# Even heads: transposing the value strip from PSUM into `vk` on VectorE instead of by an SBUF copy, TensorE transposes and a second copy

A Trainium2 kernel in raw Bass, reviewed for correctness before it was run.

## The reference

~~~python
import jax, jax.numpy as jnp
from jax import lax
import numpy as np
D_MODEL = 2048
BATCH = 1
SEQ = 128
DEPTH = 2
DEC_BATCH = 1
DEC_SEQ = 256
PAST_LEN = 128
GRID_W = 64
EXPAND = 2
E_MIX = EXPAND * D_MODEL
E_A = E_MIX // 2
E_B = E_MIX - E_A
HEAD_DIM = 128
N_HEADS_A = E_A // HEAD_DIM
NA_ROWS = 8
NA_COLS = 16
NA_QB = 16
NA_KS = NA_QB + NA_COLS
SHORT_CONV = 3
E_C = E_MIX
CONF_CONV = 31
N_EVEN = (DEPTH + 1) // 2
N_ODD = DEPTH // 2
ALPHA = (2.0 * DEPTH) ** 0.25
BETA = (8.0 * DEPTH) ** -0.25
LN_EPS = 1e-5
NEG_BIG = -1e30
kernel_name = "hybrid_natten_shortconv_conformer_dit_step"
def layernorm(x, g, b):
    xf = x.astype(jnp.float32)
    mu = jnp.mean(xf, axis=-1, keepdims=True)
    var = jnp.mean(jnp.square(xf - mu), axis=-1, keepdims=True)
    y = (xf - mu) * lax.rsqrt(var + LN_EPS)
    return (y * g.astype(jnp.float32) + b.astype(jnp.float32)).astype(x.dtype)
def dwconv(x, w):
    k = w.shape[0]
    return lax.conv_general_dilated(
        x, w[:, None, :].astype(x.dtype), window_strides=(1,),
        padding=[(k // 2, k // 2)], dimension_numbers=("NWC", "WIO", "NWC"),
        feature_group_count=x.shape[-1])
def adaln(cond, w_ada, b_ada):
    m = jax.nn.silu(cond) @ w_ada + b_ada
    shift, scale, gate = jnp.split(m, 3, axis=-1)
    return shift, scale, gate
def even_projections(h, w_in):
    return jnp.split(h @ w_in, 8, axis=-1)
def heads(t):
    b, s, _ = t.shape
    return t.reshape(b, s, N_HEADS_A, HEAD_DIM)
def short_conv_branch(bg, cg, xin, gb, conv_w):
    return jax.nn.silu(gb) * bg * dwconv(cg * xin, conv_w)
def context_attention(q, k, v):
    s = jnp.einsum("bqhd,bkhd->bhqk", q, k).astype(jnp.float32) * (HEAD_DIM ** -0.5)
    p = jax.nn.softmax(s, axis=-1).astype(v.dtype)
    o = jnp.einsum("bhqk,bkhd->bqhd", p, v)
    return o.reshape(q.shape[0], q.shape[1], E_A)
def neighbourhood_attention(q, k, v, k_ctx, v_ctx, rpb):
    bsz, t = q.shape[0], q.shape[1]
    rows = t // GRID_W
    kh = min(NA_ROWS, rows)
    ncb = GRID_W // NA_QB
    qg = q.reshape(bsz, rows, ncb, NA_QB, N_HEADS_A, HEAD_DIM)
    kg = k.reshape(bsz, rows, GRID_W, N_HEADS_A, HEAD_DIM)
    vg = v.reshape(bsz, rows, GRID_W, N_HEADS_A, HEAD_DIM)
    r = jnp.arange(rows)
    start_r = jnp.clip(r - kh // 2, 0, rows - kh)
    row_idx = start_r[:, None] + jnp.arange(kh)[None, :]
    c0 = jnp.arange(ncb) * NA_QB
    s_col = jnp.clip(c0 - NA_COLS // 2, 0, GRID_W - NA_KS)
    col_idx = s_col[:, None] + jnp.arange(NA_KS)[None, :]
    kw = kg[:, row_idx[:, :, None, None], col_idx[None, None, :, :]]
    vw = vg[:, row_idx[:, :, None, None], col_idx[None, None, :, :]]
    q_col = c0[:, None] + jnp.arange(NA_QB)[None, :]
    start_c = jnp.clip(q_col - NA_COLS // 2, 0, GRID_W - NA_COLS)
    kc = col_idx[:, None, :]
    valid = (kc >= start_c[:, :, None]) & (kc < start_c[:, :, None] + NA_COLS)
    dr_i = (row_idx - r[:, None]) + (NA_ROWS - 1)
    dc_i = jnp.clip(kc - q_col[:, :, None] + (NA_COLS - 1), 0, 2 * NA_COLS - 2)
    bias = rpb[:, dr_i[:, None, None, :, None], dc_i[None, :, :, None, :]]
    scale = HEAD_DIM ** -0.5
    s_win = jnp.einsum("brnqhd,brinjhd->bhrnqij", qg, kw).astype(jnp.float32) * scale
    s_win = s_win + bias.astype(jnp.float32)[None]
    s_win = jnp.where(valid[:, :, None, :], s_win, NEG_BIG)
    nwin = kh * NA_KS
    s_win = s_win.reshape(s_win.shape[:5] + (nwin,))
    s_ctx = jnp.einsum("brnqhd,blhd->bhrnql", qg, k_ctx).astype(jnp.float32) * scale
    p = jax.nn.softmax(jnp.concatenate([s_win, s_ctx], axis=-1), axis=-1).astype(v.dtype)
    p_win = p[..., :nwin].reshape(p.shape[:5] + (kh, NA_KS))
    p_ctx = p[..., nwin:]
    o = (jnp.einsum("bhrnqij,brinjhd->brnqhd", p_win, vw)
         + jnp.einsum("bhrnql,blhd->brnqhd", p_ctx, v_ctx))
    return o.reshape(bsz, t, E_A)
def even_context(h, w_in, conv_w, w_out):
    q, k, v, ga, bg, cg, xin, gb = even_projections(h, w_in)
    q, k, v = heads(q), heads(k), heads(v)
    o_a = context_attention(q, k, v) * jax.nn.silu(ga)
    o_b = short_conv_branch(bg, cg, xin, gb, conv_w)
    out = jnp.concatenate([o_a, o_b], axis=-1) @ w_out
    return out, k, v
def even_latent(h, k_ctx, v_ctx, w_in, conv_w, rpb, w_out):
    q, k, v, ga, bg, cg, xin, gb = even_projections(h, w_in)
    o_a = neighbourhood_attention(heads(q), heads(k), heads(v), k_ctx, v_ctx, rpb) * jax.nn.silu(ga)
    o_b = short_conv_branch(bg, cg, xin, gb, conv_w)
    return jnp.concatenate([o_a, o_b], axis=-1) @ w_out
def odd_mixer(h, w_in, conv_w, conv_b, ln_g, ln_b, w_out):
    a, b, g = jnp.split(h @ w_in, 3, axis=-1)
    u = a * jax.nn.sigmoid(b)
    u = dwconv(u, conv_w) + conv_b
    u = jax.nn.silu(layernorm(u, ln_g, ln_b))
    return (u * jax.nn.silu(g)) @ w_out
def setup_inputs(seed: int = 0) -> dict:
    key = jax.random.key(seed)
    ks = jax.random.split(key, 24)
    f32 = jnp.float32
    nrm = lambda k, s: jax.random.normal(k, s, f32)
    return {
        "x_prompt": nrm(ks[0], (BATCH, SEQ, D_MODEL)),
        "x_sample": nrm(ks[1], (DEC_BATCH, DEC_SEQ, D_MODEL)),
        "cache_k": nrm(ks[2], (DEC_BATCH, N_EVEN, PAST_LEN, N_HEADS_A, HEAD_DIM)),
        "cache_v": nrm(ks[3], (DEC_BATCH, N_EVEN, PAST_LEN, N_HEADS_A, HEAD_DIM)),
        "c": nrm(ks[4], (DEC_BATCH, D_MODEL)),
        "c_ctx": nrm(ks[5], (D_MODEL,)),
        "w_ada": nrm(ks[6], (DEPTH, D_MODEL, 3 * D_MODEL)) * D_MODEL ** -0.5,
        "b_ada": nrm(ks[7], (DEPTH, 3 * D_MODEL)) * 0.01,
        "ln_g": 1.0 + 0.01 * nrm(ks[8], (DEPTH, D_MODEL)),
        "ln_b": 0.01 * nrm(ks[9], (DEPTH, D_MODEL)),
        "w_in_even": nrm(ks[10], (N_EVEN, D_MODEL, 4 * E_A + 4 * E_B)) * D_MODEL ** -0.5,
        "conv_short_w": nrm(ks[11], (N_EVEN, SHORT_CONV, E_B)) * SHORT_CONV ** -0.5,
        "rpb": 0.02 * nrm(ks[12], (N_EVEN, N_HEADS_A, 2 * NA_ROWS - 1, 2 * NA_COLS - 1)),
        "w_out_even": nrm(ks[13], (N_EVEN, E_MIX, D_MODEL)) * (E_MIX ** -0.5) * BETA,
        "w_in_odd": nrm(ks[14], (N_ODD, D_MODEL, 3 * E_C)) * D_MODEL ** -0.5,
        "conv_conf_w": nrm(ks[15], (N_ODD, CONF_CONV, E_C)) * CONF_CONV ** -0.5,
        "conv_conf_b": 0.01 * nrm(ks[16], (N_ODD, E_C)),
        "ln_conf_g": 1.0 + 0.01 * nrm(ks[17], (N_ODD, E_C)),
        "ln_conf_b": 0.01 * nrm(ks[18], (N_ODD, E_C)),
        "w_out_odd": nrm(ks[19], (N_ODD, E_C, D_MODEL)) * (E_C ** -0.5) * BETA,
    }
def reference(x_prompt, x_sample, cache_k, cache_v, c, c_ctx, w_ada, b_ada, ln_g, ln_b,
              w_in_even, conv_short_w, rpb, w_out_even, w_in_odd, conv_conf_w, conv_conf_b,
              ln_conf_g, ln_conf_b, w_out_odd):
    y_p = x_prompt
    y_s = x_sample
    ks_new, vs_new = [], []
    for l in range(DEPTH):
        sh_c, sc_c, gt_c = adaln(c_ctx, w_ada[l], b_ada[l])
        sh_s, sc_s, gt_s = adaln(c, w_ada[l], b_ada[l])
        sh_s, sc_s, gt_s = sh_s[:, None, :], sc_s[:, None, :], gt_s[:, None, :]
        h_p = y_p * (1.0 + sc_c) + sh_c
        h_s = y_s * (1.0 + sc_s) + sh_s
        if l % 2 == 0:
            e = l // 2
            o_p, k_p, v_p = even_context(h_p, w_in_even[e], conv_short_w[e], w_out_even[e])
            o_s = even_latent(h_s, cache_k[:, e], cache_v[:, e], w_in_even[e], conv_short_w[e],
                              rpb[e], w_out_even[e])
            ks_new.append(k_p)
            vs_new.append(v_p)
        else:
            o = l // 2
            o_p = odd_mixer(h_p, w_in_odd[o], conv_conf_w[o], conv_conf_b[o], ln_conf_g[o],
                            ln_conf_b[o], w_out_odd[o])
            o_s = odd_mixer(h_s, w_in_odd[o], conv_conf_w[o], conv_conf_b[o], ln_conf_g[o],
                            ln_conf_b[o], w_out_odd[o])
        y_p = layernorm(ALPHA * y_p + gt_c * o_p, ln_g[l], ln_b[l])
        y_s = layernorm(ALPHA * y_s + gt_s * o_s, ln_g[l], ln_b[l])
    new_k = jnp.stack(ks_new, axis=1)
    new_v = jnp.stack(vs_new, axis=1)
    return (y_p, y_s, new_k, new_v)
_drawn_inputs = setup_inputs
def setup_inputs(seed=0):
    import zlib
    import numpy as np
    out = dict(_drawn_inputs(seed))
    spreads = {}
    factors = {'cache_k': 4.48,
     'cache_v': 4.059,
     'b_ada': 5.251,
     'ln_g': 12.908,
     'ln_b': 12.911,
     'rpb': 200.0,
     'conv_conf_b': 23.292,
     'ln_conf_g': 200.0,
     'ln_conf_b': 200.0}
    for name, (base, spread) in spreads.items():
        noise = np.random.default_rng([zlib.crc32(name.encode()), seed]).standard_normal(out[name].shape)
        drawn = base * np.exp(spread * noise) if base else spread * noise
        out[name] = __import__('jax').numpy.asarray(drawn.astype(out[name].dtype))
    for name, factor in factors.items():
        out[name] = (out[name] * factor).astype(out[name].dtype)
    return out
~~~

## The kernel before

This version passed the check below.

Parts that the change does not touch are left out, as marked.

~~~python
from contextlib import ExitStack
import concourse.bass as bass
from concourse import mybir
ALU = mybir.AluOpType
ACT = mybir.ActivationFunctionType
AX_X = mybir.AxisListType.X
F32 = mybir.dt.float32
F32R = mybir.dt.float32r
ds = bass.ds
P = 128
D = 2048
KD = D // P
TC, TL = 128, 256
T = TC + TL
E_MIX = 4096
KE = E_MIX // P
HEADS = 16
GRID_W = 64
ROWS = TL // GRID_W
NA_ROWS, NA_COLS = 8, 16
N_DR = 2 * ROWS - 1
SKEW_W = 2 * GRID_W
RPB_R, RPB_C = 2 * NA_ROWS - 1, 2 * NA_COLS - 1
SCALE = float(P) ** -0.5
TAPS = 31
HALO = TAPS // 2
ALPHA = 4.0 ** 0.25
LN_EPS = 1e-5
SLAB_K = 8
RING = 4
SCRATCH = 22 * 1024 + 512
PARAMS = {}
# ... lines 33 to 37 left out
N_PARAMS = _at
class Phase:
# ... lines 40 to 61 left out
    def a(self, i, k):
        return self.a0 + k + i * self.na
    def used(self, i, s):
        return self.w(i, self.weights.index((s, self.parts - 1))) + 1 + RING
    def bank(self, i, s):
# ... lines 67 to 75 left out
CHUNK = 4 * P
PARTS = 8
GROUPS = KD // 4
MAPS = [(j, a, q) for j in range(GROUPS) for a in range(2) for q in range(PARTS)]
MAP_RING = 10
PAIRS = [[(0, 0), (1, 0)], [(2, 0), (3, 0)], [(0, 1), (1, 1)], [(2, 1), (3, 1)]]
PAIRS += [[(4, 0), (4, 1)], [(5, 0), (5, 1)], [(6, 0), (7, 0)], [(6, 1), (7, 1)]]
BESIDE = [0, 2, 2, 2, 2, 0, 0, 0]
# ... lines 84 to 89 left out
AHEAD = 6
FIRST_PAIRS = [[(0, 0), (1, 0)], [(2, 0), (3, 0)], [(4, 0), (5, 0)], [(0, 1), (1, 1)], [(2, 1), (3, 1)], [(4, 1), (5, 1)]]
FIRST_PAIRS += PAIRS[6:]
FIRST = Phase(None, 1, [("w", s, q) for pair in FIRST_PAIRS for s, q in pair])
FIRST_SLOTS = list(range(AHEAD)) * 2 + list(range(RING))
EVEN = Phase(FIRST, HEADS, _order, first=1)
TOP_FREE = EVEN.w(HEADS - 1, 2 * 7 - 1) + 1 + RING
LOAD_WITH_MAPS = {15: (0, 1), 17: (2,), 19: (3,), 23: (4,), 25: (5,), 41: (6,), 43: (7,), 45: (8,), 49: (9,), 55: (10,),
                  59: (11,)}
X_WITH_MAPS = {11 + 16 * j: j for j in range(GROUPS)}
RAW_IN_START = 12
OUT_SLABS = [("w", s, q) for q in range(4) for s in range(4)]
LATE_CHUNK = HEADS - 1
# ... lines 103 to 106 left out
WITH_GATE = (1, 2, 4, 5, 7)
# ... lines 108 to 113 left out
RAMP = [(k, t) for t in range(6) for k in range(3)] + [(0, 6), (0, 7)] + [(k, t) for t in (6, 7) for k in (1, 2)]
# ... lines 115 to 121 left out
ODD_TAIL = len(_order)
# ... lines 123 to 126 left out
ODD = Phase(OUT0, 1, _order)
ODD_STRIP = {name: s for s, name in enumerate(ODD_STRIPS)}
ODD_LAST = [ODD.weights.index((s, 1)) for s in range(ODD.nstrips)]
PAIRS_ODD = ODD.nw // 2
NORM_FROM = ODD_TAIL // 2 + 5
NORM = {NORM_FROM + n: range(4 * n, 4 * n + 4) for n in range(KE // 4)}
SPLIT = {PAIRS_ODD - 2 + n: range(4 * n, 4 * n + 4) for n in range(KE // 4)}
# ... lines 134 to 136 left out
EVEN_SECTIONS = [2, 1, 0, 3, 5, 6, 4, 7]
V_, K_, Q_, GA_, CG_, XIN_, BG_, GB_ = range(8)
ADDED = {}
# ... lines 140 to 142 left out
POOLED = KD - 1
CALLS = (POOLED, KE - 2, POOLED)
BEFORE = (0, KD, KD + KE)
CLEARED = (1, 2 + POOLED, 3 + POOLED + KE - 2)
CENTERED_BY_DVE = (0, 2, 4, 6, 8, 10)
CENTERED_BY_POOL = tuple(t for t in range(KD) if t not in CENTERED_BY_DVE)
CENTERED_EARLY = (0, 2)
AFFINE_BY_DVE = (6, 11, 15)
AFFINE_BY_ACT = tuple(t for t in range(KD) if t not in AFFINE_BY_DVE)
# ... lines 152 to 164 left out
def program(nc, xT, w_ada, w_in_even, w_out_even, w_in_odd, w_out_odd, params, conf_w, rpb,
            cache_k, cache_v, mask, ident, yT, new_k, new_v):
    ctx = ExitStack()
    with ctx:
        sb = lambda name, shape, dt=F32: nc.alloc_sbuf_tensor(name, [P] + shape, dt)
        sem = lambda name: ctx.enter_context(nc.semaphore(name))
# ... lines 171 to 196 left out
        mod_next = sb("mod_next", [2, KD, 2])
        eyes = sb("eye", [P + 2])
        eye, pick = eyes[:, 0:P], eyes[:, P:P + 2]
        ones = sb("ones", [P])
        at, _ = arena("blocks", 4 * T * 4)
# ... lines 202 to 207 left out
        w_hi[RING] = placed("w_hi_sums", [SLAB_K, P], F32R, below)
        w_lo[RING] = placed("w_lo_sums", [SLAB_K, P], F32R, below + SLAB_K * P * 4)
        total = placed("total", [T], F32, at)
        rstd = placed("rstd", [T], F32, at + T * 4)
        square = [placed(f"square{e}", [T], F32, at + (2 + e) * T * 4) for e in range(2)]
        mean_col, square_col, var_col, rstd_col = (rstd[:, 4 * n:4 * n + 3] for n in range(4))
        part = placed("part", [2, CHUNK], F32, at)
        at, _ = arena("mixer_scratch", SCRATCH)
        base = at
        def scratch(name, shape):
            nonlocal at
            n = 4
            for k in shape:
                n *= k
            t = placed(name, shape, F32, at)
            at += -(-n // 32) * 32
            assert at <= base + SCRATCH
            return t
        vT, kT, qT = (scratch(n, [T]) for n in ("vT", "kT", "qT"))
        vk = scratch("vk", [3, P])
        kcT = scratch("kcT", [P])
        cv = scratch("cv", [P])
        prob = scratch("prob", [7 * P])
        probT = scratch("probT", [7, P])
        bias = scratch("bias", [2, TL])
        msk = scratch("msk", [2, TL])
        cx = scratch("cx", [T + 3])
        sgb = scratch("sgb", [T])
        stat = scratch("stat", [4, 3])
        at = base
        cw = scratch("cw", [KE, TAPS])
        PADW = T + 3 * HALO
        up = [scratch(f"up{e}", [PADW]) for e in range(2)]
        sig = [scratch(f"sig{e}", [T]) for e in range(2)]
        sg = [scratch(f"sg{e}", [T]) for e in range(2)]
        part_late = placed("part_late", [2, CHUNK], F32, at)
        lg = [scratch(f"lg{e}", [T]) for e in range(4)]
        at = base
        rows = scratch("rows", [2, CHUNK])
        bank = [nc.alloc_psum_tensor(f"bank{b}", [P, 512], F32) for b in range(8)]
        STRIP = bank[0:4]
        B_V, B_S0, B_S1, B_MISC = 4, 5, 6, 7
        acc = [bank[b][:, 0:PADW - 2 * HALO] for b in (B_V, B_MISC)]
        mean_bank, rstd_bank = bank[B_V][:, 0:T], bank[B_MISC][:, 0:T]
        made = [bank[b][:, 0:T] for b in (B_V, B_MISC, 3)]
        skew = nc.dram_tensor("skew", (HEADS, N_DR, GRID_W, SKEW_W), F32, kind="Internal").ap()
        gates = nc.dram_tensor("gates", (KE, P, T), F32, kind="Internal").ap()
        window = skew.rearrange("h r q c -> h r (q c)")[:, :, GRID_W - 1:GRID_W - 1 + GRID_W * (SKEW_W - 1)]\
            .rearrange("h r (q c) -> h q r c", q=GRID_W)[:, :, :, 0:GRID_W]
        def slot_of(ph, k):
            return FIRST_SLOTS[k] if ph is FIRST and k < FIRST.nw else ph.w(0, k) % RING
        def strip_of(ph, s):
            return bank[{CG_: B_V, XIN_: B_MISC}[s]] if ph is FIRST and s in (CG_, XIN_) else STRIP[s % RING]
        def par_of(name):
            a, b = PARAMS[name]
# ... lines 263 to 266 left out
        map_used = sem("map_used")
        hi_ready = sem("hi_ready")
        lo_ready = [sem("lo_ready_even"), sem("lo_ready_odd")]
        slab_used = sem("slab_used")
        ada_used = sem("ada_used")
        bank_free = [sem(f"bank_free{s}") for s in range(RING)]
        x_landed = [sem(f"x_landed{j}") for j in range(GROUPS)]
        eye_landed, params_landed = sem("eye_landed"), sem("params_landed")
        cond_cleared = sem("cond_cleared")
        conf_w_landed = sem("conf_w_landed")
        cond_ready = sem("cond_ready")
        rows_out, turned, mod_ready = sem("rows_out"), sem("turned"), sem("mod_ready")
        gates_stored, gates_landed = [sem(f"gates_stored{e}") for e in range(2)], [sem(f"gates_landed{e}") for e in range(4)]
        consts_ready = sem("consts_ready")
        dve_step = sem("dve_step")
        full_ready, top_ready = sem("full_ready"), sem("top_ready")
        h_ready = sem("h_ready")
        part_turned, part_summed = sem("part_turned"), sem("part_summed")
        att_T, att_S, att_PT, att_O = (sem(n) for n in ("att_T", "att_S", "att_PT", "att_O"))
        vk_ready, max_ready, exp_ready, recip_ready, p_ready, pt_ready = (
            sem(n) for n in ("vk_ready", "max_ready", "exp_ready", "recip_ready", "p_ready", "pt_ready"))
        head_done = sem("head_done")
        skewed, bias_landed, cache_landed, bias_ready = (
            sem(n) for n in ("skewed", "bias_landed", "cache_landed", "bias_ready"))
        affine_done = sem("affine_done")
        kv_stored, kt_free, y_stored = sem("kv_stored"), sem("kt_free"), sem("y_stored")
        osplit_top, osplit_ready = sem("osplit_top"), sem("osplit_ready")
        z_added, z_ready, x_scaled, total_ready = (sem(n) for n in ("z_added", "z_ready", "x_scaled", "total_ready"))
        pool_centered = sem("pool_centered")
        mean_done, centered, squared, square_used, scaled, x_ready = (
            sem(n) for n in ("mean_done", "centered", "squared", "square_used", "scaled", "x_ready"))
        u_ready, pivot_ready, pivot_applied, energy_ready = (
            sem(n) for n in ("u_ready", "pivot_ready", "pivot_applied", "energy_ready"))
        mean_taken, mean_known, context_ready = sem("mean_taken"), sem("mean_known"), sem("context_ready")
        inv_var_ready, rstd_ready = sem("inv_var_ready"), sem("rstd_ready")
        sums_ready, mean_col_ready, mean_spread, rstd_spread = (
            sem(n) for n in ("sums_ready", "mean_col_ready", "mean_spread", "rstd_spread"))
        un_ready, us_ready, mixed_ready = (sem(n) for n in ("un_ready", "us_ready", "mixed_ready"))
        def evicted(eng, ph, i, s):
            b, value = ph.bank(i, s)
            eng.wait_ge(bank_free[b], value + 1)
        def low_half(eng, ph, i, k):
            slot, _ = ph.raw(i, "w", k)
# ... lines 310 to 315 left out
        def _(sp):
            sp.dma_start(par[:], params).then_inc(params_landed, 16)
            sp.dma_start(eyes[:], ident).then_inc(eye_landed, 16)
            for e in range(2):
                sp.sem_inc(lo_ready[e], RING // 2)
            sp.sem_inc(ada_used, RING)
            def load(ph, i, r, src):
                slot = (ph.raw0 + r) % RING
# ... lines 324 to 327 left out
                else:
                    sp.wait_ge(ada_used, ph.a(i, k) + 1 + RING)
                sp.sem_inc(slots_found, 1)
                sp.dma_start(raw_flat[slot][:, 0:src.shape[1]], src).then_inc(raw_landed[slot], 16)
            def slab_of(ph, r, slabs, strip):
# ... lines 333 to 347 left out
            for n in range(len(MAPS)):
# ... lines 349 to 352 left out
                for r in LOAD_WITH_MAPS.get(n, ()):
                    load_even(0, r, FIRST)
            for r in range(RAW_IN_START, FIRST.nraw):
                load_even(0, r, FIRST)
            with sp.Fori(1, EVEN.bodies) as i:
                for r in range(EVEN.nraw):
# ... lines 359 to 382 left out
        def _(pe):
            for b in range(RING):
                pe.sem_inc(bank_free[b], 1)
            pe.sem_inc(mod_ready, 1)
            def slab(ph, i, k, hi, lo, blocks_ready=None, t0=0, t1=SLAB_K):
                s, q = ph.weights[k]
                b, value = ph.bank(i, s)
                out = (strip_of(ph, s) if ph is FIRST else STRIP[b])[:, 0:T]
                slot = slot_of(ph, k)
                odd, ready = ph.low(i, k)
                if t0 == 0:
                    if q == 0 and not (ph is FIRST and s in (CG_, XIN_)):
                        pe.wait_ge(bank_free[b], value)
                    pe.wait_ge(lo_ready[odd], ready)
                for t in range(t0, t1):
# ... lines 398 to 404 left out
                if t1 == SLAB_K:
                    mm.then_inc(slab_used, 1)
            def map_slots(j, a, q):
                if q == 0 and (j or a):
# ... lines 409 to 427 left out
            def ahead(k, t0, t1):
                slab(FIRST, 0, k, h_hi, h_lo, (h_ready, 0), t0, t1)
            for j in range(GROUPS):
                for a in range(2):
# ... lines 432 to 445 left out
            pe.wait_ge(h_ready, KD)
            pe.sem_inc(head_done, 1)
            def turn_partials(i):
                pe.wait_ge(ada_used, EVEN.a(i, PARTS - 1) + 1 + RING)
                for n in range(8):
                    ins = pe.transpose(bank[B_S0 + n // 4][:, n % 4 * P:(n % 4 + 1) * P],
                                       part[:, n % 2, n // 2 * P:(n // 2 + 1) * P], eye)
                ins.then_inc(part_turned, 1)
            def turn_late():
                pe.wait_ge(ada_used, OUT0.a(OUT0.bodies - 1, 3) + 1 + RING)
                for n in range(8):
                    ins = pe.transpose(bank[(B_V, B_MISC)[n // 4]][:, n % 4 * P:(n % 4 + 1) * P],
                                       part_late[:, n % 2, n // 2 * P:(n // 2 + 1) * P], eye)
                ins.then_inc(part_turned, 1)
            def even_head(i, first):
                def strip(s):
                    k = EVEN.weights.index((s, 0))
                    slab(EVEN, i, k, h_hi, h_lo)
                    slab(EVEN, i, k + 1, h_hi, h_lo)
                if first:
                    slab(FIRST, 0, 2 * BG_, h_hi, h_lo, None, 0, SLAB_K // 2)
                    evicted(pe, FIRST, 0, CG_)
                else:
                    for k in range(8):
                        slab(EVEN, i, k, h_hi, h_lo)
                    strip(CG_)
                evicted(pe, EVEN, i, V_)
                evicted(pe, EVEN, i, K_)
                pe.wait_ge(head_done, i + 1)
                for j in range(3):
                    ins = pe.transpose(bank[B_V][:, j * P:(j + 1) * P], vT[:, j * P:(j + 1) * P], eye)
                ins.then_inc(att_T, 1)
                if first:
                    slab(FIRST, 0, 2 * BG_, h_hi, h_lo, None, SLAB_K // 2, SLAB_K)
                    evicted(pe, FIRST, 0, XIN_)
                else:
                    slab(EVEN, i, 2 * XIN_, h_hi, h_lo)
                    turn_partials(i)
                    slab(EVEN, i, 2 * XIN_ + 1, h_hi, h_lo)
                evicted(pe, EVEN, i, Q_)
                pe.wait_ge(cache_landed, 32 * i + 32)
                if not first:
                    pe.wait_ge(part_summed, 2 * i)
                for qt, b in ((0, B_S0), (1, B_S1)):
                    q_tile = qT[:, TC + qt * P:TC + (qt + 1) * P]
                    pe.matmul(bank[b][:, 0:TL], q_tile, kT[:, TC:T], start=True, stop=True)
                    pe.matmul(bank[b][:, TL:TL + P], q_tile, kcT[:], start=True, stop=True)
                pe.matmul(bank[B_MISC][:, 0:P], qT[:, 0:TC], kT[:, 0:TC], start=True, stop=True).then_inc(att_S, 1)
                for k in range(2 * BG_ + first, 2 * BG_ + 3):
                    slab(EVEN, i, k, h_hi, h_lo)
                pe.wait_ge(p_ready, i + 1)
                for j in range(3):
                    for qt in range(2):
                        n = 2 * j + qt
                        pe.transpose(bank[B_S0 + n // 4][:, n % 4 * P:(n % 4 + 1) * P],
                                     prob[:, qt * 3 * P + j * P:qt * 3 * P + (j + 1) * P], eye)
                pe.transpose(bank[B_S1][:, 2 * P:3 * P], prob[:, 6 * P:7 * P], eye).then_inc(att_PT, 1)
                slab(EVEN, i, 2 * BG_ + 3, h_hi, h_lo)
                pe.wait_ge(pt_ready, 2 * i + 2)
                pe.wait_ge(vk_ready, i + 1)
                pe.matmul(bank[B_V][:, 0:TC], vk[:, 0, :], probT[:, 6, :], start=True, stop=True)
                for j, v in enumerate((vk[:, 1, :], vk[:, 2, :], cv[:])):
                    mm = pe.matmul(bank[B_V][:, TC:T], v, probT[:, 2 * j:2 * j + 2, :].rearrange("p a b -> p (a b)"),
                                   start=(j == 0), stop=(j == 2))
                mm.then_inc(att_O, 1)
            even_head(0, True)
            with pe.Fori(1, EVEN.bodies) as i:
# ... lines 513 to 530 left out
            def spread(b, column):
                for n in range(T // P):
                    ins = pe.transpose(bank[b][:, n * P:(n + 1) * P], column[:, n:n + 1].to_broadcast([P, P]), eye)
                return ins
            def token_moments(call, src, count):
# ... lines 536 to 566 left out
            HIGH_FIRST = 3
            for t in range(HIGH_FIRST):
                pe.wait_ge(top_ready, KD + t + 1)
                for k in range(3):
                    if not t:
                        odd, ready = ODD.low(0, k)
                        pe.wait_ge(bank_free[ODD.bank(0, k)[0]], ODD.bank(0, k)[1])
                        pe.wait_ge(lo_ready[odd], ready)
                    slot, out = ODD.w(0, k) % RING, STRIP[ODD.bank(0, k)[0]][:, 0:T]
                    pe.matmul(out, w_hi[slot][:, t, :], h_hi[:, t, :], start=(t == 0), stop=False)
                    pe.matmul(out, w_lo[slot][:, t, :], h_hi[:, t, :], start=False, stop=False)
                pe.wait_ge(h_ready, KD + t + 1)
                for k in range(3):
                    slot, out = ODD.w(0, k) % RING, STRIP[ODD.bank(0, k)[0]][:, 0:T]
                    pe.matmul(out, w_hi[slot][:, t, :], h_lo[:, t, :], start=False, stop=False)
            for k, t in RAMP[3 * HIGH_FIRST:]:
# ... lines 583 to 593 left out
        def _(act):
            act.sem_inc(slab_used, RING)
            def split_high(ph, i, pair):
                for k in (2 * pair, 2 * pair + 1):
                    high_half(ph, i, k)
            def high_half(ph, i, k):
                slot, turn = ph.raw(i, "w", k)
                mine = slot_of(ph, k)
                act.wait_ge(raw_landed[slot], 16 * (turn + 1))
                if ph is not FIRST or k >= FIRST.nw:
                    act.wait_ge(slab_used, ph.w(i, k) + 1)
                elif k >= AHEAD:
                    act.wait_ge(slab_used, RING + k - AHEAD + 1)
                act.activation(w_hi[mine][:], raw[slot][:], ACT.Copy).then_inc(hi_ready, 1)
            act.wait_ge(params_landed, 16)
            act.wait_ge(cond_cleared, 1)
            act.activation(cond[:, :, 0:2], par_of("cond").rearrange("p (t c) -> p t c", c=2),
                           ACT.Silu).then_inc(cond_ready, 1)
            for t in range(KD):
                act.wait_ge(full_ready, t + 1)
                act.activation(h_hi[:, t, :], full[t % 2][:], ACT.Copy).then_inc(top_ready, 1)
                for k in {3: range(0, 6), 7: range(6, 9), 11: range(9, 12)}.get(t, ()):
                    high_half(FIRST, 0, k)
            def last_gate(i):
                act.wait_ge(slab_used, EVEN.used(i, GB_))
                act.activation(sgb[:], STRIP[GB_ % RING][:, 0:T], ACT.Silu).then_inc(bank_free[GB_ % RING], 1)
            def even_head(i, first):
                ph = FIRST if first else EVEN
                def strip_out(s, to, func):
                    act.wait_ge(slab_used, ph.used(i, s))
                    act.activation(to, strip_of(ph, s)[:, 0:T], func).then_inc(bank_free[s % RING], 1)
                if first:
                    high_half(FIRST, 0, 12)
                else:
                    last_gate(i - 1)
                    split_high(EVEN, i, 1)
                    split_high(EVEN, i, 2)
                    split_high(EVEN, i, 3)
                strip_out(V_, vT[:], ACT.Copy)
                if first:
                    high_half(FIRST, 0, 13)
                act.wait_ge(kt_free, i + 1)
                strip_out(K_, kT[:], ACT.Copy)
                if not first:
                    split_high(EVEN, i, 4)
                strip_out(Q_, qT[:], ACT.Copy)
                strip_out(GA_, o[:, ds(i, 1), :], ACT.Silu)
                if not first:
                    split_high(EVEN, i, 5)
                strip_out(CG_, o[:, ds(i + HEADS, 1), :], ACT.Copy)
                if first:
                    split_high(FIRST, 0, 7)
                act.wait_ge(att_T, i + 1)
                act.wait_ge(kt_free, i + 1)
                act.activation(vk[:].rearrange("p a b -> p (a b)"), bank[B_V][:, 0:3 * P], ACT.Copy).then_inc(vk_ready, 1)
                if not first:
                    split_high(EVEN, i, 6)
                    split_high(EVEN, i, 7)
                act.wait_ge(max_ready, i + 1)
                for n, (a, b) in enumerate(((0, 3), (3, 6), (6, 7))):
                    p = prob[:, a * P:b * P]
                    act.activation(p, p, ACT.Exp, bias=stat[:, 0, n:n + 1],
                                   accum_out=stat[:, 1, n:n + 1]).then_inc(exp_ready, 1)
                act.wait_ge(recip_ready, i + 1)
                for n, (a, b) in enumerate(((0, 3), (3, 6), (6, 7))):
                    p = prob[:, a * P:b * P]
                    ins = act.activation(p, p, ACT.Copy, scale=stat[:, 3, n:n + 1])
                ins.then_inc(p_ready, 1)
                split_high(FIRST if first else EVEN, i, 8)
                act.wait_ge(att_PT, i + 1)
                act.activation(probT[:, 0:4, :].rearrange("p a b -> p (a b)"), bank[B_S0][:], ACT.Copy)\
                   .then_inc(pt_ready, 1)
                act.activation(probT[:, 4:7, :], bank[B_S1][:, 0:3 * P].rearrange("p (a b) -> p a b", a=3),
                               ACT.Copy).then_inc(pt_ready, 1)
            even_head(0, True)
            with act.Fori(1, EVEN.bodies) as i:
                even_head(i, False)
            act.wait_ge(slab_used, TOP_FREE)
            act.wait_ge(head_done, HEADS // 2 + 1)
            for k in range(4):
                act.activation(o_hi[:, k, :], o[:, k, :], ACT.Copy).then_inc(osplit_top, 1)
            last_gate(HEADS - 1)
            for k in range(4, SLAB_K):
                act.activation(o_hi[:, k, :], o[:, k, :], ACT.Copy).then_inc(osplit_top, 1)
            def out_projection(ph, layer):
                def advance(n):
                    k = n - 2
                    if SLAB_K <= k < KE:
                        if k == SLAB_K:
                            act.wait_ge(head_done, HEADS + 1)
                            act.wait_ge(slab_used, ph.w0 + RING)
                        act.activation(o_hi[:, k, :], o[:, k, :], ACT.Copy).then_inc(osplit_top, 1)
                def body(i, first, last):
                    for pair in range(8):
# ... lines 688 to 719 left out
            for t in range(KD):
# ... lines 721 to 723 left out
                act.wait_ge(full_ready, KD + t + 1)
                act.activation(h_hi[:, t, :], made[t % 3], ACT.Copy).then_inc(top_ready, 1)
                if t in (10, 11):
                    high_half(ODD, 0, t - 6)
            for e in range(2):
                act.sem_inc(gates_stored[e], 16)
            def gate_out(s, c):
                act.wait_ge(slab_used, ODD.used(0, s))
                act.wait_ge(gates_stored[c % 2], 16 * (c // 2 + 1))
                b, _ = ODD.bank(0, s)
                act.activation(sg[c % 2][:], STRIP[b][:, 0:T], ACT.Silu).then_inc(bank_free[b], 1)
                evicted(act, ODD, 0, s)
                act.dma_start(gates[c], sg[c % 2][:]).then_inc(gates_stored[c % 2], 16)
            def sigmoid_out(s, c):
                act.wait_ge(slab_used, ODD.used(0, s))
                if c >= 2:
                    evicted(act, ODD, 0, ODD_STRIP["a", c - 2])
                b, _ = ODD.bank(0, s)
                act.activation(sig[c % 2][:], STRIP[b][:, 0:T], ACT.Sigmoid).then_inc(bank_free[b], 1)
            def gate_in(k):
                if k >= 4:
# ... lines 745 to 747 left out
            def odd_step(n):
                for k in SPLIT.get(n, ()):
                    act.wait_ge(mixed_ready, k + 1)
                    if k == 0:
                        act.wait_ge(slab_used, ODD.w(0, ODD.nw - 5) + 1 + RING)
                    if k == KD // 2:
                        act.wait_ge(slab_used, OUT1.w0 + RING)
                    act.activation(o_hi[:, k, :], o[:, k, :], ACT.Copy).then_inc(osplit_top, 1)
                for k in NORM.get(n, ()):
                    g, b = (par_of(name)[:, k:k + 1] for name in ("conf_g", "conf_lb"))
# ... lines 758 to 793 left out
        def _(dve):
# ... lines 795 to 855 left out
            def even_head(i, first):
# ... lines 857 to 859 left out
                def map_ahead():
# ... lines 861 to 872 left out
                                alternate(ins, starts=(k == 0 and t == 0 and c == 0))
                    ins.then_inc(ada_used, 1)
                    dve.wait_ge(ada_used, EVEN.a(i, k) + 1 + RING)
                def strip_ahead(n):
                    for h in range(2):
                        low_half(dve, FIRST if first else EVEN, i, 2 * n + 2 + h)
                        if not first and BESIDE[n] > h:
                            map_ahead()
                if first:
                    for j in range(GROUPS):
                        row_out(j, 0)
                        for k in {1: (4, 5), 2: (6, 7), 3: (10, 11)}.get(j, ()):
                            low_half(dve, FIRST, 0, k)
                        row_out(j, 1)
                        finish(j)
                        for k in {0: (0, 1, 2, 3), 2: (8, 9)}.get(j, ()):
                            low_half(dve, FIRST, 0, k)
                    low_half(dve, FIRST, 0, 12)
                    low_half(dve, FIRST, 0, 13)
                else:
                    for n in range(5):
                        strip_ahead(n)
                    strip_ahead(XIN_)
                if not first:
                    sum_partials(i)
                mix = o[:, ds(i + HEADS, 1), :].rearrange("p a b -> p (a b)")
                xin = strip_of(FIRST if first else EVEN, XIN_)
                dve.wait_ge(slab_used, (FIRST if first else EVEN).used(i, XIN_))
                evicted(dve, EVEN, i, CG_)
                dve.tensor_tensor(cx[:, 1:1 + TC], xin[:, 0:TC], mix[:, 0:TC], ALU.mult)
                ins = dve.tensor_tensor(cx[:, 2 + TC:2 + T], xin[:, TC:T], mix[:, TC:T], ALU.mult)
                ins.then_inc(bank_free[XIN_ % RING], 1)
                evicted(dve, EVEN, i, XIN_)
                strip_ahead(BG_)
                for tap in range(3):
                    wt = par_of("short_w")[:, ds(i + tap * KD, 1)]
                    for a, b, z in ((0, TC, 0), (TC, T, 1)):
                        src, dst = cx[:, a + z + tap:b + z + tap], mix[:, a:b]
                        if tap == 0:
# ... lines 912 to 914 left out
                    step(ins)
                dve.wait_ge(att_S, i + 1)
                dve.wait_ge(bias_ready, i + 1)
                for qt, b in ((0, B_S0), (1, B_S1)):
                    at0 = qt * 3 * P
                    dve.scalar_tensor_tensor(prob[:, at0:at0 + TL], bank[b][:, 0:TL], SCALE, bias[:, qt, :],
                                             ALU.mult, ALU.add)
                    dve.tensor_scalar(prob[:, at0 + TL:at0 + 3 * P], bank[b][:, TL:3 * P], SCALE, None, ALU.mult)
                step(dve.tensor_scalar(prob[:, 6 * P:7 * P], bank[B_MISC][:, 0:P], SCALE, None, ALU.mult))
                dve.tensor_reduce(stat[:, 2, 0:2], prob[:, 0:6 * P].rearrange("p (a b) -> p a b", a=2), AX_X, ALU.max)
                step(dve.tensor_reduce(stat[:, 2, 2:3], prob[:, 6 * P:7 * P], AX_X, ALU.max))
                dve.tensor_scalar(stat[:, 0, :], stat[:, 2, :], -1.0, None, ALU.mult).then_inc(max_ready, 1)
                dve.wait_ge(exp_ready, 3 * i + 3)
                dve.reciprocal(stat[:, 3, :], stat[:, 1, :]).then_inc(recip_ready, 1)
                dve.wait_ge(slab_used, EVEN.used(i, BG_))
                ins = dve.tensor_tensor(mix, mix, STRIP[BG_ % RING][:, 0:T], ALU.mult)
                ins.then_inc(bank_free[BG_ % RING], 1)
                evicted(dve, EVEN, i, BG_)
                strip_ahead(GB_)
            def head_out(i):
                mix = o[:, ds(i + HEADS, 1), :].rearrange("p a b -> p (a b)")
                evicted(dve, EVEN, i, GB_)
                step(dve.tensor_tensor(mix, mix, sgb[:], ALU.mult))
                head = o[:, ds(i, 1), :].rearrange("p a b -> p (a b)")
                dve.wait_ge(att_O, i + 1)
                evicted(dve, EVEN, i, GA_)
                dve.tensor_tensor(head, head, bank[B_V][:, 0:T], ALU.mult).then_inc(head_done, 1)
            def sum_partials(i):
                dve.wait_ge(part_turned, i)
                for h, b in enumerate((B_S0, B_S1)):
                    dve.tensor_reduce(mod_flat[:, ds((i - 1) * 8 + 4 * KD + 4 * h, 4)],
                                      bank[b][:, 0:4 * P].rearrange("p (a b) -> p a b", a=4), AX_X, ALU.add)\
                       .then_inc(part_summed, 1)
            even_head(0, True)
            with dve.Fori(1, EVEN.bodies) as i:
                steps.enter(i - 1, EVEN_STEPS)
                even_head(i, False)
            steps.leave(EVEN.bodies - 1)
# ... lines 953 to 973 left out
            def out_projection(ph, layer):
# ... lines 975 to 978 left out
                def body(i, first, last):
                    for pair in range(8):
# ... lines 981 to 1011 left out
                        for s in {6: (0, 1), 7: (2, 3)}.get(pair, ()):
                            t = 4 * i + s
                            dve.wait_ge(slab_used, ph.used(i, s))
                            dve.wait_ge(x_scaled, KD * layer + t + 1)
                            for c, (a, b) in reversed(tuple(enumerate(((0, TC), (TC, T))))):
                                g = mod[:, 3 * layer + 2, t, c:c + 1]
                                ins = dve.scalar_tensor_tensor(x[:, t, a:b], STRIP[s][:, a:b], g, x[:, t, a:b],
                                                               ALU.mult, ALU.add)
                            if i == 0:
                                ins.then_inc(z_added, 1)
                                dve.wait_ge(z_added, 4 * layer + t + 1)
                            else:
                                ins.then_inc(z_ready, 1)
                                dve.wait_ge(z_ready, KD * layer + t + 1)
                            dve.sem_inc(bank_free[s], 1)
                for n in () if layer else STEPS_OF[-1]:
                    advance(n)
# ... lines 1029 to 1041 left out
            def sum_late():
                dve.wait_ge(part_turned, LATE_CHUNK + 1)
                for h, b in enumerate((B_V, B_MISC)):
                    at0 = LATE_CHUNK * 8 + 4 * KD + 4 * h
                    ins = dve.tensor_reduce(mod_flat[:, at0:at0 + 4],
# ... lines 1047 to 1158 left out
            def product(c):
                s = ODD_STRIP["a", c]
                dve.wait_ge(slab_used, ODD.used(0, s))
                evicted(dve, ODD, 0, s + 1)
                b, _ = ODD.bank(0, s)
                u = up[c % 2]
                dve.tensor_tensor(u[:, HALO:HALO + TC], STRIP[b][:, 0:TC], sig[c % 2][:, 0:TC], ALU.mult)
                dve.tensor_tensor(u[:, 2 * HALO + TC:2 * HALO + T], STRIP[b][:, TC:T], sig[c % 2][:, TC:T], ALU.mult)\
                   .then_inc(bank_free[b], 1)
                evicted(dve, ODD, 0, s)
            product(0)
# ... lines 1170 to 1191 left out
        def _(pool):
# ... lines 1193 to 1215 left out
            def context_out(i):
                pool.wait_ge(skewed, 16)
                pool.wait_ge(vk_ready, i + 1)
                pool.dma_start(nv_v[:, ds(i * P, P)], vk[:, 0, :]).then_inc(kv_stored, 16)
                pool.dma_start(new_k[ds(i, 1)].rearrange("a d t -> (a d) t"), kT[:, 0:TC]).then_inc(kv_stored, 16)
                pool.wait_ge(kv_stored, 32 * i + 32)
                pool.sem_inc(kt_free, 1)
# ... lines 1223 to 1226 left out
            for dr in range(N_DR):
                pool.wait_ge(slab_used, 6 + dr + 1 + RING)
                skew_of(1, HEADS, dr, dr + 1)
            context_out(0)
# ... lines 1231 to 1306 left out
STEPS_OF = {-1: range(0, 8), 0: range(8, 12), 1: range(12, 16), 2: range(16, 20), 3: range(20, 24),
            4: range(24, 29), 5: range(29, KE + 3)}
EVEN_STEPS = 6 + PARTS * 3
_pairs = [(j, a, q) for j in range(GROUPS) for a in range(2) for q in range(0, PARTS, 2)]
UNITS = [(k, t) for q, t0 in ((0, 0), (0, 4), (1, 0)) for k in range(AHEAD * q, AHEAD * q + AHEAD) for t in range(t0, t0 + 4)]
WITH_MAPS = {pair: UNITS[3 * n:3 * n + 3] for n, pair in enumerate(_pairs[10:])}
UNITS_LEFT = UNITS[3 * len(WITH_MAPS):]
_INS = ["xT", "w_ada", "w_in_even", "w_out_even", "w_in_odd", "w_out_odd", "params", "conf_w", "rpb",
        "cache_k", "cache_v", "mask", "ident"]
_OUTS = [("yT", (P, KD, T)), ("new_k", (HEADS, P, TC)), ("new_v", (1, 1, TC, HEADS, P))]
def kernel(**inputs):
# ... lines 1318 to 1345 left out
    a["mask"] = np.tile(outside, (2, 2 * ROWS)).reshape(P, 2, TL)
    nc = bacc.Bacc("TRN2", target_bir_lowering=False, num_devices=1)
    arrays, args = {}, []
    for name in _INS:
        v = np.ascontiguousarray(a[name])
        arrays[f"in_{name}_dram"] = v
        args.append(nc.dram_tensor(f"in_{name}_dram", v.shape, mybir.dt.from_np(v.dtype), kind="ExternalInput").ap())
    for name, shape in _OUTS:
        args.append(nc.dram_tensor(f"out_{name}_dram", shape, F32, kind="ExternalOutput").ap())
# ... lines 1355 to 1359 left out
~~~

## The change

Each even head needs the values token-major in `vk`. They used to go from PSUM to `vT` by ScalarE, through three TensorE transposes into bank `B_V`, and then to `vk` by ScalarE again. The change lets VectorE read the value strip straight from its PSUM bank and write `vk` in sixteen instructions, each covering three 32×32 blocks. This takes two copies off ScalarE and three transposes off TensorE, and drops the `vT` buffer and the `att_T` semaphore. VectorE now signals `vk_ready` and releases the strip's bank.

~~~diff
--- before.py
+++ after.py
@@ -222,9 +222,9 @@
             t = placed(name, shape, F32, at)
             at += -(-n // 32) * 32
             assert at <= base + SCRATCH
             return t
-        vT, kT, qT = (scratch(n, [T]) for n in ("vT", "kT", "qT"))
+        kT, qT = (scratch(n, [T]) for n in ("kT", "qT"))
         vk = scratch("vk", [3, P])
         kcT = scratch("kcT", [P])
         cv = scratch("cv", [P])
         prob = scratch("prob", [7 * P])
@@ -281,9 +281,9 @@
         dve_step = sem("dve_step")
         full_ready, top_ready = sem("full_ready"), sem("top_ready")
         h_ready = sem("h_ready")
         part_turned, part_summed = sem("part_turned"), sem("part_summed")
-        att_T, att_S, att_PT, att_O = (sem(n) for n in ("att_T", "att_S", "att_PT", "att_O"))
+        att_S, att_PT, att_O = (sem(n) for n in ("att_S", "att_PT", "att_O"))
         vk_ready, max_ready, exp_ready, recip_ready, p_ready, pt_ready = (
             sem(n) for n in ("vk_ready", "max_ready", "exp_ready", "recip_ready", "p_ready", "pt_ready"))
         head_done = sem("head_done")
         skewed, bias_landed, cache_landed, bias_ready = (
@@ -468,14 +468,10 @@
                 else:
                     for k in range(8):
                         slab(EVEN, i, k, h_hi, h_lo)
                     strip(CG_)
-                evicted(pe, EVEN, i, V_)
                 evicted(pe, EVEN, i, K_)
                 pe.wait_ge(head_done, i + 1)
-                for j in range(3):
-                    ins = pe.transpose(bank[B_V][:, j * P:(j + 1) * P], vT[:, j * P:(j + 1) * P], eye)
-                ins.then_inc(att_T, 1)
                 if first:
                     slab(FIRST, 0, 2 * BG_, h_hi, h_lo, None, SLAB_K // 2, SLAB_K)
                     evicted(pe, FIRST, 0, XIN_)
                 else:
@@ -628,9 +624,8 @@
                     last_gate(i - 1)
                     split_high(EVEN, i, 1)
                     split_high(EVEN, i, 2)
                     split_high(EVEN, i, 3)
-                strip_out(V_, vT[:], ACT.Copy)
                 if first:
                     high_half(FIRST, 0, 13)
                 act.wait_ge(kt_free, i + 1)
                 strip_out(K_, kT[:], ACT.Copy)
@@ -642,11 +637,8 @@
                     split_high(EVEN, i, 5)
                 strip_out(CG_, o[:, ds(i + HEADS, 1), :], ACT.Copy)
                 if first:
                     split_high(FIRST, 0, 7)
-                act.wait_ge(att_T, i + 1)
-                act.wait_ge(kt_free, i + 1)
-                act.activation(vk[:].rearrange("p a b -> p (a b)"), bank[B_V][:, 0:3 * P], ACT.Copy).then_inc(vk_ready, 1)
                 if not first:
                     split_high(EVEN, i, 6)
                     split_high(EVEN, i, 7)
                 act.wait_ge(max_ready, i + 1)
@@ -887,11 +879,15 @@
                         finish(j)
                         for k in {0: (0, 1, 2, 3), 2: (8, 9)}.get(j, ()):
                             low_half(dve, FIRST, 0, k)
                     low_half(dve, FIRST, 0, 12)
+                    turn_values(i, FIRST)
                     low_half(dve, FIRST, 0, 13)
                 else:
-                    for n in range(5):
+                    for n in range(3):
+                        strip_ahead(n)
+                    turn_values(i, EVEN)
+                    for n in range(3, 5):
                         strip_ahead(n)
                     strip_ahead(XIN_)
                 if not first:
                     sum_partials(i)
@@ -930,8 +926,18 @@
                 ins = dve.tensor_tensor(mix, mix, STRIP[BG_ % RING][:, 0:T], ALU.mult)
                 ins.then_inc(bank_free[BG_ % RING], 1)
                 evicted(dve, EVEN, i, BG_)
                 strip_ahead(GB_)
+            def turn_values(i, ph):
+                dve.wait_ge(slab_used, ph.used(i, V_))
+                dve.wait_ge(kt_free, i + 1)
+                values = STRIP[V_ % RING][:, 0:T].rearrange("p (a b) -> p a b", b=P)
+                for c in range(0, P, 32):
+                    for t in range(0, P, 32):
+                        ins = dve.transpose(vk[t:t + 32, :, c:c + 32], values[c:c + 32, :, t:t + 32])
+                ins.then_inc(vk_ready, 1)
+                dve.wait_ge(vk_ready, i + 1)
+                dve.sem_inc(bank_free[V_ % RING], 1)
             def head_out(i):
                 mix = o[:, ds(i + HEADS, 1), :].rearrange("p a b -> p (a b)")
                 evicted(dve, EVEN, i, GB_)
                 step(dve.tensor_tensor(mix, mix, sgb[:], ALU.mult))
~~~

## The check

The check is the build for the chip, then a run in the instruction-level simulator with its race detector on. The run must end, and the outputs must be finite and agree with the reference within bounds. The ways it can end:

A. it passes
B. a data race: two accesses to the same memory (SBUF, PSUM or DRAM) that nothing orders, a PSUM bank conflict among them
C. a semaphore race: a wait that different increments can meet, or an increment or clear that is not ordered with a wait and can change what the wait sees
D. deadlock or hang: instructions wait on each other for ever, whether the build finds the cycle, the simulator stops, or the run times out
E. NaN or inf turns up in an output or on the way
F. wrong values: finite, but they differ from the reference by more than the check allows
G. a read of memory that was never written or still holds another tile's data, or an access out of bounds
H. the build refuses the kernel: no space, an operand or instruction that the hardware rules do not allow, or a check of the builder such as low-precision accumulation
I. the chip stops the program with an error

## The review, before the run

**kT and the context output (least trusted).** `context_out(i)` on the Pool queue waits for `vk_ready` ≥ i+1. It then stores both `vk[:, 0, :]` and `kT[:, 0:TC]`.

Before the change, ScalarE raised `vk_ready` from its copy into `vk`. That copy came after `strip_out(K_, kT[:], ACT.Copy)` in ScalarE's program, so the one wait covered `kT` as well. Now VectorE raises it, so the question is whether VectorE's position implies the `kT` copy.

For i ≥ 1, VectorE has run `strip_ahead(0..2)`, which are the low halves of k = 2..7. Any dependence of these on ScalarE's high halves reaches only `split_high(EVEN, i, 3)`, and ScalarE issues that before the `K_` copy. Pair 4 (k = 8, 9) follows the copy, but its low half is in `strip_ahead(3)`, after `turn_values`.

The remaining waits do not help:
- `slab_used` for `V_` is reached at slab k = 4, while K ends at k = 5.
- `kt_free` concerns head i−1.
- `skewed` ≥ 16 is a constant.

So ScalarE's write of `kT` and the Pool DMA's read have no visible ordering in heads 1 to 15. Only an unshown Pool wait on this head's K could save it. The natural waits there, freeing the cache and bias buffers, concern the previous head.

Head 0 is covered by accident. Pool first waits for `slab_used` ≥ 6+6+1+4 = 17, which is thirteen slabs. TensorE finishes the thirteenth only after `evicted(pe, EVEN, i, K_)`.

**vk reuse.** Slab V of head i follows head i−1's `att_O` matmuls in TensorE's order, so `slab_used` covers the PE reads. `kt_free` covers the DMA read. The PE consumer still waits for `vk_ready`. Safe.

**Strip bank 0.** `vk_ready` is attached to the last transpose and waited on before `sem_inc(bank_free[0])`, so all the reads are over. For i ≥ 1 the CG slab waits for that release, so there is no bank conflict.

**bank_free[0] in head 0.** CG lives in `B_V`, so ScalarE's CG increment and VectorE's V increment are now unordered. The visible waits want 3 = 1+1+1 and need both. Nothing visible waits for 2. Acceptable.

**Deadlock.** In head 0, `low_half(12)` precedes `turn_values`, which needs `slab_used` 11 (slab 6). TensorE's `evicted(pe, FIRST, 0, CG_)` needs that turn but not low half 13. In later heads the low halves up to k = 7 are ready before the turn, and CG needs only the turn and k = 8, 9. No cycle.

**Scratch overlays.** Removing `vT` shifts the attention buffers down by 1536 bytes. `vk` is now at 3072–4608, under `rows` (0–4096) and `cw` (0–3968).
- VectorE's `finish(3)` precedes `turn_values`, and slab V needs every h tile, so `rows` should be done.
- The `cw` load was already over `kT` and `qT`. If its hidden wait covers only the score matmuls, `vk` would be exposed; a wait on the last head would be enough.
- `sgb` now meets `lg[3]`, but that is a phase later.

**Layout.** `values[c, a, t]` goes to `vk[t, a, c]` in 32×32 blocks. The Trainium skill's VectorE page says this engine transposes only 32×32 blocks, and the 4×4 grid of block moves completes the 128×128 transpose. Each instruction has one PSUM input, fp32 in and out, with start partitions on multiples of 32. The three-dimensional operand is a small build risk.

**Numerics.** The transposes only move data, so precision is not at risk. If the race went unreported, `new_k` could hold the previous head's keys.

Chances: A 10%, B 73%, C 3%, D 2%, E 1%, F 4%, G 1%, H 6%, I 0%.

Forecast: B.

## The result

The version failed with a data race.

~~~text
RaceCondition: Single-core race (core 0)
READ(kT_77) without proper synchronization with prior op WRITE(kT_77) which is Activation instruction #55, but this READ is only synchronized with Activation instructions through #54. The current op is SDMA packets on SWDGE queue 0 (qPoolDynamic) engines 0,1,2,3,4,5,6,7,8,9,10,11,12,13,14,15 (#24 on engine 0).
Prior Instruction I-11212 : ACT Activation wait:S[slab_used]>=R[Activation_tmp_11209] out=[dt.float32@kT_77_set:[[384, 128], [1, 384]]] in=[dt.float32@bank1_set:[[512, 128], [1, 384]], 0, 1, 0] func=ActivationFunctionType.Copy  update:S[bank_free1]++1
Current Instruction I-17039 :  PL DMACopy out=[dt.float32@out_new_k_dram_set:R[Pool_tmp_17000][[128, 128], [1, 128]], R64[Pool_bcreg1_lo:Pool_bcreg1_hi]] in=[dt.float32@kT_77_set:[[384, 128], [1, 128]], R64[Pool_bcreg1_lo:Pool_bcreg1_hi]] queue=qPoolDynamic mode=Copy oob_is_err=True cce_op=AluOpType.bypass single_packet=False ant_dge_precooked=False  update:S[kv_stored]+=16
~~~

## The repair

A later version passed the same check. Against the failing version:

~~~diff
--- before.py
+++ after.py
@@ -1217,18 +1217,19 @@
                     band = window[ds(i, 1), :, ROWS - 1 - r:2 * ROWS - 1 - r, :].rearrange("a q r c -> (a q) r c")
                     pool.dma_start(bias[rows, r // 2, :].rearrange("p (k c) -> p k c", k=ROWS), band)\
                         .then_inc(bias_landed, 16)
                 pool.wait_ge(bias_landed, 16 * (ROWS + 1) + i * (16 * ROWS))
                 pool.tensor_tensor(bias[:], bias[:], msk[:], ALU.add).then_inc(bias_ready, 1)
             def context_out(i):
                 pool.wait_ge(skewed, 16)
                 pool.wait_ge(vk_ready, i + 1)
                 pool.dma_start(nv_v[:, ds(i * P, P)], vk[:, 0, :]).then_inc(kv_stored, 16)
+                evicted(pool, EVEN, i, K_)
                 pool.dma_start(new_k[ds(i, 1)].rearrange("a d t -> (a d) t"), kT[:, 0:TC]).then_inc(kv_stored, 16)
                 pool.wait_ge(kv_stored, 32 * i + 32)
                 pool.sem_inc(kt_free, 1)
             cache_of(0)
             pool.wait_ge(skewed, 16)
             bias_of(0)
             pool.wait_ge(h_ready, KD)
             for dr in range(N_DR):
                 pool.wait_ge(slab_used, 6 + dr + 1 + RING)
~~~

## Why

The fault is that `vk_ready` changed engines while one of its readers still used it to vouch for a different buffer. In `context_out`, the line `pool.wait_ge(vk_ready, i + 1)` stands before two stores: one from `vk[:, 0, :]` and one from `kT[:, 0:TC]`. No other wait shown there concerns the `kT` written in the same head.

Before the change, ScalarE raised `vk_ready` from its copy of `bank[B_V]` into `vk`. In ScalarE's program that copy came after `strip_out(K_, kT[:], ACT.Copy)`. Seeing `vk_ready` therefore also meant that `kT` had been written.

The change deletes that ScalarE copy. VectorE now raises the semaphore, with `ins.then_inc(vk_ready, 1)` in `turn_values`, and VectorE reaches that line without waiting for the `K_` copy:
- `ph.used(i, V_)` asks for slabs only up to the V strip's last one, which comes before K's last.
- `kt_free` at i+1 comes from the previous head's stores.
- The low halves in `strip_ahead(0)` to `strip_ahead(2)` cover k = 2 to 7, and their high halves come before the `K_` copy on ScalarE.

The tool's numbers can be counted out from the ScalarE code, taking one number per `act.activation` and starting at 1. The conditioning `Silu` is 1. The 16 `h_hi` copies and the high halves 0 to 11 bring it to 29.

Head 0 adds:
- two high halves (12 and 13), reaching 31;
- the `K_`, `Q_`, `GA_` and `CG_` strips, reaching 35;
- pair 7, reaching 37;
- three `Exp`, reaching 40, and three scaled copies, reaching 43;
- pair 8, reaching 45, and two `probT` copies, reaching 47.

In trip i = 1, `last_gate(i - 1)` is 48 and `split_high` for pairs 1, 2 and 3 is 49 to 54. The `K_` copy into `kT` is then 55.

This matches the message. The write is "Activation instruction #55", from `bank1` into `kT`, and the read is synchronized "only … through #54". Number 54 is the high half of k = 7, the last one that VectorE's low halves could have made it wait for. The reader is the Pool DMA that writes `out_new_k_dram`.

Head 0 has its own cover. Pool first waits for `slab_used` up to 6 + 6 + 1 + 4 = 17, which is thirteen slabs. TensorE completes the thirteenth only after `evicted(pe, EVEN, i, K_)`.

The repair is the single line `evicted(pool, EVEN, i, K_)`, placed before the `new_k` store. It waits for `bank_free[1]` to reach the value that ScalarE's `K_` copy itself adds through `then_inc(bank_free[s % RING], 1)`. Strip `XIN_` also counts on that semaphore. In heads 1 to 15 its increment cannot stand in for the `K_` one, because TensorE passes `evicted(pe, EVEN, i, K_)` before it runs the `XIN_` slabs. In head 0 the `XIN_` slabs are finished earlier, but VectorE raises their increment after `evicted(dve, EVEN, i, CG_)`, and ScalarE copies `CG_` after `K_`.

The Pool queue now waits on the completion of the very write it depends on. This cures the fault and does not merely silence the checker. The value store stays ahead of the new wait, so it is not held up by the keys. The VectorE transposes, the moved bank release and the smaller scratch are unchanged in the version that passed, so none of them was at fault.

The evidence does not settle whether the failing run had already read wrong keys, because the detector stopped it. The body of `low_half` is left out, so its wait on ScalarE is inferred from the "#54" in the message.

## On a chip

It could do harm: after head 0 nothing ordered the DMA after ScalarE's copy, so `new_k` could receive the previous head's keys or a mixture, with no error. This rests on the code and on the Trainium skill's big-picture architecture page, which says the engines run independently and that unsynchronized access to the same memory is a real hazard. How often the timing would lose on silicon is not shown; the copy has only one more slab to wait for than the transposes, so it may often win.

## The review in hindsight

The review named the fault and the letter. The deciding step was to ask what `vk_ready` proved apart from `vk`: "the one wait covered `kT` as well". It then traced VectorE's path to the new increment and found that it "reaches only `split_high(EVEN, i, 3)`". That pair ends at the tool's #54, with the `K_` copy next as #55. It also explained why head 0 is covered.

The build risk it gave the three-dimensional transpose operand, and its doubts about the scratch overlays and about `bank_free[0]` in head 0, did not materialise. Those lines are unchanged in the version that passed.

## What to carry to other kernels

When a semaphore's increment moves to another engine, list every waiter and everything each one touches after the wait. A wait named for one buffer may also cover earlier writes of the old engine through that engine's program order, and the move can drop this cover silently. For each such buffer, find what the new engine had itself waited for, or add a wait on the write's own completion, as the repair did with `evicted(pool, EVEN, i, K_)`. Check the loop trips apart from the first, since a prologue wait can cover the first head alone.
